# Two-layer forward pass: delta-rule recurrence, then pooled and gated mixing, with states

A Trainium2 kernel in Tile, and a series of changes to it. Each change is traced through the code, then its result is given.

The kernel runs 1088 token columns, 64 of them samples, through two layers in three blocks `BLK`. Dense projections go through `product`, which multiplies weights and activations split into `hi` and `lo` parts and accumulates in PSUM. After each half of a product `half_done` steps generator streams (`prep`, `merge`, `chain`, `rwkv_sample`, `layer_norm`), which trace their work between the dense matmuls at counts set by `PLAN`, `D` and literal yields; equal counts are served in list order. Tile derives dependencies from the traced order, PE executes in exactly that order, and the other engines may be reordered. Tagged slots such as `tm`, `pp`, `i4` and `big` limit how many tiles are live.

## The inputs

The reference program's inputs, by name, type and shape:

~~~text
x_prompt: float32 [1, 1024, 1024]
x_sample: float32 [8, 8, 1024]
state_conv: float32 [1, 8, 2, 512]
state_shift: float32 [1, 8, 1664]
state_wkv: float32 [1, 8, 8, 64, 64]
state_pool: float32 [1, 8, 15, 512]
norm_w: float32 [2, 1024]
final_norm_w: float32 [1024]
w_in_even: float32 [1, 1024, 4224]
conv_w: float32 [1, 3, 512]
shift_mu: float32 [1, 1664]
w0: float32 [1, 512]
w2: float32 [1, 64, 512]
a0: float32 [1, 512]
a2: float32 [1, 64, 512]
k_k: float32 [1, 512]
k_a: float32 [1, 512]
r_k: float32 [1, 8, 64]
gn_g: float32 [1, 512]
gn_b: float32 [1, 512]
w_out_even: float32 [1, 1024, 1024]
w_in_odd: float32 [1, 1024, 2560]
pool_w: float32 [1, 4, 128, 128]
pool_scale: float32 [1, 512]
v_ln_g: float32 [1, 512]
v_ln_b: float32 [1, 512]
spatial_w: float32 [1, 4, 128, 128]
spatial_b: float32 [1, 4, 128]
w_out_odd: float32 [1, 1024, 1024]
~~~

## The kernel

This version passes the check below. Parts that the changes do not touch are left out, as marked.

~~~python
import numpy as np
import concourse.bass as bass
import concourse.tile as tile
from concourse import mybir
F32 = mybir.dt.float32
F32R = mybir.dt.float32r
AF = mybir.ActivationFunctionType
ALU = mybir.AluOpType
AX = mybir.AxisListType
PSUM = bass.MemoryType.PSUM
DRAM = bass.MemoryType.DRAM
KT = 8
RB = 10
WB = 4
PLB = 6
NT = 1088
D = (1, 2, 4, 1)
PLAN = {"sample": 37, "prep": (22, 86, 152), "recur": (84, 156, 215)}
BLK = ((0, 320), (320, 384), (704, 384))
KAPPA = float(np.exp(-0.5))
RMS_EPS, LN_EPS, GN_EPS = 1e-6, 1e-5, 64e-5
PV = {}
_o = 0
for _n, _w in (("norm0", 8), ("norm1", 8), ("normf", 8), ("mu", 13), ("k_k", 4), ("k_a", 4), ("r_k", 4),
               ("a0", 4), ("gn_g", 4), ("gn_b", 4), ("cw0", 4), ("cw1", 4), ("cw2", 4),
               ("pscale", 4), ("ln_g", 4), ("ln_b", 4), ("w0", 4)):
    PV[_n] = (_o, _w)
    _o += _w
PV_W = _o
CS = {}
_o = 0
for _n, _w in (("ident", 128), ("mG", 128), ("mGm", 128), ("mGs", 128), ("half", 1), ("halfm", 1), ("bd", 2),
               ("bd128", 128), ("bmask", 8), ("tri128", 128), ("icnt", 64)):
    CS[_n] = (_o, _w)
    _o += _w
CS_W = _o
def constants():
    c = np.zeros((128, CS_W), np.float32)
    def put(name, a):
        o, w = CS[name]
        c[:a.shape[0], o:o + w] = a
    i = np.arange(128)
    put("ident", np.eye(128))
    j = np.arange(64)
    si, ti = (i % 64)[:, None], j[None]
# ... lines 46 to 49 left out
    put("mGs", g * np.tile(si // 8 == ti // 8, (1, 2)))
    put("half", half)
    put("halfm", np.roll(half, 64, 0))
    put("bd", (i[:, None] // 64 == np.arange(2)[None]))
    put("bd128", (i[:, None] // 64 == i[None] // 64))
    put("bmask", ((i % 64)[:, None] // 8 == np.arange(8)[None]))
    put("tri128", (i[:, None] <= i[None]))
# ... lines 57 to 62 left out
def build(nc, tc, a):
    from contextlib import ExitStack
    ctx = ExitStack()
    ctx.enter_context(tc.manual_schedule(engines={mybir.EngineType.PE}))
    def pool(name, bufs=1, space=None, es=ctx, **kw):
        if space is not None:
            kw["space"] = space
        return es.enter_context(tc.tile_pool(name=name, bufs=bufs, **kw))
    def mk(p, shape, name, bufs=1, dt=F32):
        return p.tile(list(shape), dt, name=name, tag=name, bufs=bufs)
    V, A, G, PE = nc.vector, nc.scalar, nc.gpsimd, nc.tensor
    mm, tt, stt = PE.matmul, V.tensor_tensor, V.scalar_tensor_tensor
    act = A.activation
    cpool = pool("const")
# ... lines 77 to 81 left out
    def C(name, rows=128):
        o, w = CS[name]
        return cst[:rows, o:o + w]
    def P(name, j):
        o, w = PV[name]
        return pv[:, o + j:o + j + 1]
    ident = C("ident")
    nhalf = mk(cpool, [128, 8], "nhalf")
    G.memset(nhalf, 0.5)
# ... lines 91 to 108 left out
    G.memset(onesc, 1.0)
    urgent = tc.high_priority
    ydr = {}
    x1dr = {}
    first = {}
    def weight(src):
        out = []
        for q in range(2):
            raw = mk(wpool, [128, 4, 128], "wraw", 4)
            with tc.issue_after(first["x"].pop(0) if len(first["x"]) > 1 else first["x"][0]):
                nc.sync.dma_start(raw, src[:, 4 * q:4 * q + 4, :])
            hi = mk(wpool, [128, 4, 128], "whi", WB, F32R)
            lo = mk(wpool, [128, 4, 128], "wlo", WB, F32R)
            with tc.high_priority():
                A.copy(hi, raw)
                tt(lo, raw, hi.bitcast(F32), ALU.subtract)
            out.append((hi, lo))
        return out
    streams, halves = [], [0]
    def weave(gen, at):
        streams.append([at, gen])
    def step(x):
        with tc.high_priority(tc.cur_priority - tc.cur_priority // 10 - 20):
            d = next(x[1], None)
        if d is None:
            streams.remove(x)
        else:
            x[0] += d
    def half_done():
        halves[0] += 1
        while streams and (x := min(streams, key=lambda x: x[0]))[0] <= halves[0]:
            step(x)
    def finish():
        while streams:
            step(min(streams, key=lambda x: x[0]))
    def product(ps, w, h, c0, n):
        for k in range(KT):
            wh, wl = w[k // 4]
            hh, hl = h[k]
            mm(ps, wh[:, k % 4, :], hh[:, c0:c0 + n], start=k == 0, stop=False)
            mm(ps, wh[:, k % 4, :], hl[:, c0:c0 + n], start=False, stop=False)
            mm(ps, wl[:, k % 4, :], hh[:, c0:c0 + n], start=False, stop=k == KT - 1)
            if k in (3, 7):
                half_done()
    def split_to(hi, lo, x):
        A.copy(hi, x)
        tt(lo, x, hi.bitcast(F32), ALU.subtract)
    def token_rstd(acc, n, ms, psp, pname, pb=2):
        ng = (n + 127) // 128
        ss = mk(psp, [128, 512], pname, pb)
        for g in range(ng):
            t = min(128, n - 128 * g)
            mm(ss[:t, g:g + 1], acc[:, 128 * g:128 * g + t], onesc[:, 0:1], start=True, stop=True)
        for g, k, t in ((0, n // 128, 128), (n // 128, 1, n % 128)):
            if t:
                V.tensor_scalar(ms[:t, g:g + k], ss[:t, g:g + k], 1.0 / 1024, RMS_EPS, ALU.mult, ALU.add)
                G.tensor_tensor(ms[:t, g:g + k], ms[:t, g:g + k], nhalf[:t, 0:k], ALU.pow)
    def spread_rstd(ms, n, sp, psp, pname, dname="d", rstd=None, pb=2):
        ng = (n + 127) // 128
        rx = mk(sp, [128, 384], dname, 1).rearrange("p (g t) -> p g t", g=3)
        rt = mk(psp, [128, 512], pname, pb)
        for g, k, t in ((0, n // 128, 128), (n // 128, 1, n % 128)):
            if t:
                V.tensor_copy(rx[:t, g:g + k, :], ms[:t, g:g + k].unsqueeze(2).broadcast_to([t, k, 128]))
        for g in range(ng):
            t = min(128, n - 128 * g)
            PE.transpose(rt[:, 128 * g:128 * g + t], rx[:t, g, :], ident[:t, :t])
        if rstd is None:
            rstd = mk(sp, [128, 384], "rms_r", 1)
        A.copy(rstd[:, :n], rt[:, :n])
        return rstd
    l0, l0r = ExitStack(), ExitStack()
    ring = pool("ring", es=l0r, side="right")
    ev = pool("ev", es=l0r, side="right")
    units = pool("units", es=l0)
    rw = pool("rw", es=l0)
    pc = pool("pc", 4, space=PSUM, es=l0)
    spare = [1, 0, 0]
    def psum_d(n):
        t = mk(pc, [128, 512], "pp", 4) if spare and spare.pop() else mk(pd, [128, 512], "dn", 2)
        return t[:, :n]
    wa2 = mk(cpool, [128, 512], "wa2")
# ... lines 191 to 230 left out
        def rstd():
            token_rstd(acc, n, B.ms0, pc, "pp", 4)
            yield 1
            spread_rstd(B.ms0, n, ev, pc, "pp", "d", XTs[2].rearrange("p a b -> p (a b)"), 4)
            B.rstd = XTs[2].rearrange("p a b -> p (a b)")[:, :n]
            B.rstd2 = XTs[1].rearrange("p a b -> p (a b)")[:, :n]
            act(B.rstd2, B.rstd, AF.Square)
# ... lines 238 to 252 left out
    def rms_token(B):
        B.ms0 = mk(ev, [128, 4], "rms_m", 2)
        token_rstd(B.acc, B.n, B.ms0, pd, "dn")
    def rms_spread(B):
        B.rstd = spread_rstd(B.ms0, B.n, ev, pd, "dn")
# ... lines 258 to 273 left out
    def shift_product(B, j, h):
        w = weight(a["win0"][16 + j])
        ps = psum_d(B.n)
        product(ps, w, h, 0, B.n)
        return ps
# ... lines 279 to 299 left out
    def shifted(B, j, ps, out):
        with urgent():
            q, d = shift_tile(B, j, ps)
            stt(out, d[:, :B.n], P("mu", j), q[:, 1:1 + B.n], ALU.mult, ALU.add)
# ... lines 304 to 322 left out
    def in_proj_bz(B, h):
        n = B.n
        B.sz = mk(dr, [128, 4, 384], f"zd{B.i}")
        for p in range(4):
            w = weight(a["win0"][29 + p])
            ps = psum_d(n)
            product(ps, w, h, 0, n)
            z = mk(ev, [128, 384], "yst", 2)
            if B.i == 0:
                tt(z[:, :n], ps, B.rstd, ALU.mult)
            act(z[:, :n], z[:, :n] if B.i == 0 else ps, AF.Silu)
            nc.sync.dma_start(B.sz[:, p, :n], z[:, :n])
# ... lines 335 to 339 left out
        def part(t):
            w = weight(a["win0"][t])
            ps = psum_d(n)
            product(ps, w, h, 0, n)
            return ps
# ... lines 345 to 394 left out
    G.memset(go_on8[:, ::8], 0.0)
    def tmp(name="tm", bufs=3):
        return mk(rw, [128, 512], name, bufs)
    def pp():
        return mk(pc, [128, 512], "pp", 4)
    def big4(name="iv"):
        return mk(rw, [128, 32, 32], name, 2)
    def v3(x, n=4):
        return x.rearrange("p (a b) -> p a b", a=n)
    def of_half(x, e, how="(p e) s t -> e s p t"):
        return x.rearrange(how, e=2)[e]
# ... lines 406 to 419 left out
    def rwkv_prep(B, t0, T, g):
# ... lines 421 to 424 left out
        BK = B.BK[g] = mk(units, [128, 4, 2, 2, 64], "BK", 3)
        AR = B.AR[g] = mk(units, [128, 4, 2, 2, 64], "AR", 3)
        sb, sk, sa, sr = (X[:, :, 0:ng_, q, :] for X in (BK, AR) for q in (0, 1))
        def c4(x):
            return x.rearrange("p a (c s) -> p a c s", c=nc_)
# ... lines 430 to 452 left out
        def slot(e, q):
            r = slice(64 * e, 64 * e + 64)
            return r, BK[r, :, :, q ^ e, :]
        lt = tmp()
        for p in range(4):
            s = slice(p * T, (p + 1) * T)
            act(lt[:, s], lw[:, s], AF.Tanh, bias=w0h[:, p:p + 1], scale=0.5)
        V.tensor_scalar(lt[:, :4 * T], lt[:, :4 * T], 1.0, None, ALU.add)
        V.tensor_tensor_scan(lt[:, :4 * T], go_on8 if g is None else go_on, lt[:, :4 * T], 0.0, ALU.mult, ALU.add)
        Pp = mk(rw, [128, 520], "Pp", 1)[:, :4 * nc_ * (Lc + 1)].rearrange("p (a c s) -> p a c s", a=4, c=nc_)
        G.memset(Pp[:, :, :, 0:1], 1.0)
        c4p = lt[:, :4 * T].rearrange("p (a c s) -> p a c s", a=4, c=nc_)
        act(Pp[:, :, :, 1:], c4p, AF.Exp, scale=-0.5 * KAPPA)
        iP = tmp("iP", 1)[:, :4 * T].rearrange("p (a c s) -> p a c s", a=4, c=nc_)
        act(iP, c4p, AF.Exp, scale=0.5 * KAPPA)
        x = tmp()
        A.copy(v3(x[:T], 8), rna[:T].unsqueeze(2).broadcast_to([T, 8, 64]))
        yield D[1]
        rT = pp()
        for p in range(4):
            PE.transpose(rT[:, p * T:(p + 1) * T], x[:T, p * 128:(p + 1) * 128], ident[:T, :T])
        kkn = tmp("kkn", 1)[:, :4 * T]
        for p in range(4):
            stt(v3(kkn)[:, p, :], rT[:, p * T:(p + 1) * T], kkn_[:, p:p + 1], B.KS[:, p, cols], ALU.mult, ALU.mult)
        kv4 = kkn.rearrange("p (a c s) -> p a c s", a=4, c=nc_)
        kp = tmp()[:, :4 * T]
        for p in range(4):
            s = slice(p * T, (p + 1) * T)
            act(kp[:, s], ta[:, s], AF.Identity, scale=kah[:, p:p + 1], bias=kah1[:, p:p + 1])
        tt(v3(kp), v3(kp), B.KS[:, :, cols], ALU.mult)
        stt(ta, ta, 1.0, kkn, ALU.add, ALU.mult)
        def scaled(x, q):
            x = x.rearrange("p (a c s) -> p a c s", a=4, c=nc_)
            if g is None:
                tt(m4((sb, sk)[q]), x, iP, ALU.mult)
            else:
                for e in range(2):
                    r, o = slot(e, q)
                    tt(o, x[r], iP[r], ALU.mult)
        tt(m4(sa), kv4, Pp[:, :, :, 0:Lc], ALU.mult)
        scaled(ta, 0)
        scaled(kp, 1)
        tt(m4(sr), c4(B.R[:, :, cols]), Pp[:, :, :, 1:], ALU.mult)
        m = [C("mGs")] * 2 if g is None else [C("mG"), C("mGm")]
        for c in range(ng_):
            yield D[2 + c]
            ci = 4 if g is None else 2 * g + c
            gp = [pp(), pp()]
            GT = mk(rw, [128, 8, 128], "GT", 6)
            for p in range(4):
                for e in range(2):
                    r = slice(64 * e, 64 * e + 64)
                    mm(gp[e][:, p * 128:(p + 1) * 128], BK[r, p, c, :, :].rearrange("p a s -> p (a s)"),
                       AR[r, p, c, :, :].rearrange("p a s -> p (a s)"), start=True, stop=True)
            for e in range(2):
                tt(GT[:, e::2, :], v3(gp[e]), m[e].unsqueeze(1).broadcast_to([128, 4, 128]), ALU.mult)
            B.GT[ci] = GT
            i = 0 if g is None else B.i0 + ci
            if g is None:
                nc.gpsimd.dma_start(B.dl[i].rearrange("h s t -> s h t"), GT[0:64, :, 0:64])
            else:
                for e in range(2):
                    nc.gpsimd.dma_start(of_half(B.dl[i], e), GT[64 * e:64 * e + 64, e::2, 0:64])
        if g is None:
            B.PCs = mk(rw, [128, 4, 8], "PCs")
            V.tensor_copy(B.PCs, Pp[:, :, :, Lc])
        else:
            V.tensor_copy(B.PC[:, 2 * g:2 * g + 2].rearrange("k c p -> k p c"), Pp[:, :, :, Lc])
        for p in range(4):
            stt(v3(kp)[:, p, :], v3(kp)[:, p, :], P("r_k", p), B.R[:, p, cols], ALU.mult, ALU.mult)
        def tail():
            yield 1
            bon = pp()
            mm(bon[:, :4 * T], C("bd128"), kp, start=True, stop=True)
            bv = tmp()[:, :4 * T]
            tt(v3(bv), B.Vt[:, :, cols], v3(bon[:, :4 * T]), ALU.mult)
            nc.sync.dma_start(B.bon[:, :, cols], v3(bv))
            yield 1
            vps = pp()
            for p in range(4):
                PE.transpose(vps[:T, p * 128:(p + 1) * 128], B.Vt[:, p, cols], ident)
            vt = tmp()
            A.copy(vt[:T].rearrange("t (e p v) -> t p e v", e=2, p=4),
                   vps[:T].rearrange("t (p e v) -> t p e v", e=2, p=4))
            nc.sync.dma_start(B.vd[cols, :], vt[:T])
        weave(tail(), halves[0])
    def rwkv_inverse(B):
        nch, i0 = B.nch, B.i0
        n8 = nch * 8
        Q = 2 * n8
        Lb = big4()
        for (t0, T, g) in B.gl:
            lo, k = (0, 1) if g is None else (i0 + 2 * g, 2)
            for b in range(2):
                nc.gpsimd.dma_start(Lb[b * n8 + 8 * lo:b * n8 + 8 * (lo + k)],
                                    B.dl[lo:lo + k, :, 32 * b:32 * b + 32, 32 * b:32 * b + 32].rearrange(
                                        "i h s t -> (i h) s t"))
        X = big4()
        G.memset(X[:Q], 0.0)
        G.memset(X[:Q].rearrange("p a b -> p (a b)")[:, 0:1024:33], 1.0)
        prod = mk(rw, [128, 256], "prod")
        for q in range(31):
            k, r = q + 1, 31 - q
            o = X[:Q, 0:k, k:32]
            pr = prod[:Q, 0:k * r].rearrange("p (k r) -> p k r", k=k)
            tt(pr, X[:Q, 0:k, q:q + 1].broadcast_to([Q, k, r]),
               Lb[:Q, q:q + 1, k:32].broadcast_to([Q, k, r]), ALU.mult)
            tt(o, o, pr, ALU.add)
        for b in range(2):
            nc.gpsimd.dma_start(B.dl[:, :, 32 * b:32 * b + 32, 32 * b:32 * b + 32].rearrange("i h k t -> (i h) k t"),
                                X[b * n8:(b + 1) * n8])
        Xn = big4()
        V.tensor_copy(Xn[:n8], X[:n8].rearrange("p k i -> p i k"))
        B.dn = mk(dr, [nch, 8, 32, 32], f"dn{B.i}")
        nc.gpsimd.dma_start(B.dn.rearrange("i h k t -> (i h) k t"), Xn[:n8])
    def rwkv_merge(B, g):
        if g is None:
            t = B.XT[None] = XTs[2]
            nc.sync.dma_start(t[0:64], B.dl[0].rearrange("h k t -> k h t"))
            yield 1
            return
        XT = B.XT[g] = XTs[g]
        X11 = mk(rw, [128, 8, 32], "x11", 1)
        i = 2 * g + B.i0
        for e in range(2):
            nc.sync.dma_start(X11[64 * e:64 * e + 32], B.dn[i:i + 2].rearrange("i (p e) u s -> e u (i p) s", e=2)[e])
            nc.sync.dma_start(XT[64 * e:64 * e + 64], B.dl[i:i + 2].rearrange("i (p e) k t -> e k (i p) t", e=2)[e])
        yield 1
        qps = pp()
        for c in range(2):
            for p in range(4):
                j = 4 * c + p
                for e in range(2):
                    mm(qps[64 * e + 32:64 * e + 64, j * 32:j * 32 + 32],
                       B.GT[2 * g + c][64 * e:64 * e + 32, 2 * p + e, 32:64], X11[64 * e:64 * e + 32, j, :],
                       start=True, stop=True)
        qs = mk(rw, [128, 8, 32], "qs", 1)
        for e in range(2):
            r = slice(64 * e + 32, 64 * e + 64)
            A.copy(qs[r], v3(qps[r, 0:256], 8))
        yield 1
        xps = pp()
        for j in range(8):
            for e in range(2):
                r = slice(64 * e + 32, 64 * e + 64)
                mm(xps[64 * e:64 * e + 32, j * 32:j * 32 + 32], qs[r, j, :], XT[r, j, 32:64], start=True, stop=True)
        for e in range(2):
            r = slice(64 * e, 64 * e + 32)
            A.copy(XT[r, :, 32:64], v3(xps[r, 0:256], 8))
        for c in range(2):
            for e in range(2):
                r = slice(64 * e, 64 * e + 64)
                A.copy(B.GT[2 * g + c][r, e::2, 0:64], B.AR[g][r, :, c, 0, :])
    def vload(B, dst, l0_, e):
        nc.sync.dma_start(dst, B.vd[l0_:l0_ + 64, 256 * e:256 * e + 256].rearrange("s (p v) -> s p v", p=4))
    def vload2(B, dst, l0_):
        for e in range(2):
            vload(B, dst[64 * (1 - e):64 * (1 - e) + 64, :, e, :], l0_, e)
    def sample_parts(B):
        t = big4("i4").rearrange("p a b -> p (a b)")
        bkT, UV = v3(t[:, 0:512], 8), v3(t[:, 512:1024], 8)
        for e in range(2):
            vload(B, UV[64:128, e::2, :], 0, e)
        bps = pp()
        for p in range(4):
            PE.transpose(bps[:, p * 128:(p + 1) * 128], B.BK[None][:, p, 0, :, :].rearrange("p a s -> p (a s)"), ident)
        A.mul(bkT, v3(bps, 8), C("half"))
        return bkT, UV
    def chunk_parts(B, g, c):
        t = big4("i4").rearrange("p a b -> p (a b)")
        bkT, UV = (t[:, q:q + 512].rearrange("s (p e k) -> s p e k", p=4, e=2) for q in (0, 512))
        vload2(B, UV, B.gl[g + B.i0][0] + 64 * c)
        bps = [pp(), pp()]
        for p in range(4):
            for e in range(2):
                r = slice(64 * e, 64 * e + 64)
                PE.transpose(bps[e][:, p * 64:(p + 1) * 64], B.BK[g][r, p, c, :, :].rearrange("p a s -> p (a s)"),
                             ident[r, r])
        for e in range(2):
            A.mul(bkT[:, :, e, :], v3(bps[e][:, 0:256]), C("halfm" if e else "half"))
        return bkT, UV
    def group_norm(yp, T):
        y3 = v3(yp[:T], 8)
        sm = mk(rw, [128, 8], "gsm", 1)
        V.tensor_reduce(sm[:T], y3, AX.X, ALU.add)
        V.tensor_scalar(sm[:T], sm[:T], 1.0 / 64, None, ALU.mult)
        yc = tmp("yc", 2)
        yc3 = v3(yc[:T], 8)
        tt(yc3, y3, sm[:T].unsqueeze(2).broadcast_to([T, 8, 64]), ALU.subtract)
        sq = tmp("iP", 1)
        act(sq[:T], yc[:T], AF.Square)
        vs = mk(rw, [128, 8], "gvs", 1)
        V.tensor_reduce(vs[:T], v3(sq[:T], 8), AX.X, ALU.add)
        V.tensor_scalar(vs[:T], vs[:T], 1.0 / 64, GN_EPS, ALU.mult, ALU.add)
        G.tensor_tensor(vs[:T], vs[:T], nhalf[:T], ALU.pow)
        tt(yc3, yc3, vs[:T].unsqueeze(2).broadcast_to([T, 8, 64]), ALU.mult)
        return yc
    def group_out(B, yc, t0, T):
        bz = tmp()[:, :4 * T]
        nc.sync.dma_start(v3(bz), B.bon[:, :, t0:t0 + T])
        z = tmp()[:, :4 * T]
        nc.sync.dma_start(v3(z), B.sz[:, :, t0:t0 + T])
        ft = pp()
        if T == 64:
            for p in range(4):
                PE.transpose(ft[:, p * T:(p + 1) * T], yc[:T, p * 128:(p + 1) * 128], ident[:T, :T])
        else:
            for c in range(2):
                for p in range(4):
                    for e in range(2):
                        r, q = slice(64 * e, 64 * e + 64), p * T + 64 * c
                        j = (4 * c + p) * 64
                        mm(ft[r, q:q + 64], yc[r, j:j + 64], ident[r, r], start=True, stop=True)
        y = tmp("iP", 1)[:, :4 * T]
        for p in range(4):
            s = slice(p * T, (p + 1) * T)
            act(y[:, s], ft[:, s], AF.Identity, scale=P("gn_g", p), bias=P("gn_b", p))
        tt(y, y, bz, ALU.add)
        tt(y, y, z, ALU.mult)
        nc.sync.dma_start(B.yr[:, :, t0:t0 + T], v3(y))
    def rwkv_chunk(B, g, c, parts, yps):
        l0_ = B.gl[g + B.i0][0] + 64 * c
        XT, AR, GT = B.XT[g], B.AR[g], B.GT[2 * g + c]
        bkT, UV = parts
        SV = state["SV"]
        half = [slice(0, 64), slice(64, 128)]
        heads = [(p, e) for p in range(4) for e in range(2)]
        if SV is None:
            SV = mk(rw, [128, 4, 2, 64], "SV", 2)
            for e in range(2):
                G.memset(SV[half[e], :, e, :], 0.0)
        if (g, c) == (0, 0):
            vload2(B, SV, l0_)
        def cols(p, q=0):
            return slice(q + 64 * p, q + 64 * p + 64)
        rps = mk(pc, [128, 512], "pch", 1)
        for p, e in heads:
            mm(rps[half[e], cols(p)], GT[:, 2 * p + e, 0:64], SV[:, p, e, :], start=True, stop=True)
        RH = mk(rw, [128, 4, 64], "RH", 1)
        A.copy(RH, v3(rps[:, 0:256]))
        for p, e in heads:
            mm(yps[half[e], cols(p, 256 * c)], AR[half[e], p, c, 1, :], SV[half[e], p, e, :],
               start=p == 0, stop=False, skip_group_check=True)
        yield 1
        ups = mk(pc, [128, 512], "pch", 1)
        for p, e in heads:
            mm(ups[half[e], cols(p)], XT[half[e], 4 * c + p, :], RH[half[e], p, :], start=True, stop=True)
        for e in range(2):
            A.copy(UV[half[e], :, e, :], v3(ups[half[e], 0:256]))
        yield 1
        sps = mk(pc, [128, 512], "pch", 1)
        for p, e in heads:
            mm(sps[half[e], cols(p)], bkT[:, p, e, :], UV[:, p, e, :], start=True, stop=True)
        for p, e in heads:
            mm(yps[half[e], cols(p, 256 * c)], GT[:, 2 * p + e, 64:128], UV[:, p, e, :], start=False, stop=True,
               skip_group_check=True)
        yield 1
        SVn = mk(rw, [128, 4, 2, 64], "SV", 2)
        last = (g, c) == (B.ng - 1, 1)
        for e in range(2):
            s3 = v3(sps[half[e], 0:256])
            tt(s3, s3, SV[half[e], :, e, :], ALU.add)
            tt(SVn[half[e], :, e, :], s3, B.PC[half[e], 2 * g + c, :].unsqueeze(2).broadcast_to([64, 4, 64]), ALU.mult)
        if not last:
            vload2(B, SVn, l0_ + 64)
        elif B.i == 2:
            for e in range(2):
                nc.sync.dma_start(of_half(a["wkvp"], e, "k (p e) v -> e k p v"), SVn[half[e], :, e, :])
        state["SV"] = SVn
    def rwkv_sample(B):
        GT, AR = B.GT[4], B.AR[None]
        def s0(p):
            t = tmp()
            nc.sync.dma_start(t, a["wkv"][2 * p:2 * p + 2].rearrange("e k b v -> (e k) (b v)"))
            return v3(t, 8)
        ab = mk(rw, [128, 8, 128], "GT", 6).rearrange("k (p e) (q t) -> k p e q t", e=2, q=2)
        G.memset(ab, 0.0)
        for e in range(2):
            A.copy(ab[64 * e:64 * e + 64, :, e], AR[64 * e:64 * e + 64, :, 0])
        ra = [pp(), pp()]
        ra = [x.rearrange("v (p b e q t) -> v p b e q t", p=2, b=4, e=2, q=2) for x in ra]
        for p in range(4):
            yield 1
            S0 = s0(p)
            for b in range(4):
                mm(ra[p // 2][:, p % 2, b], S0[:, 2 * b:2 * b + 2, :].rearrange("k b v -> k (b v)"),
                   ab[:, p, :, :, 16 * b:16 * b + 16], start=True, stop=True)
        yield 1
        r1 = v3(tmp(), 8)
        ys = mk(rw, [128, 4, 64], "RH", 1)
        for u in range(2):
            for o in range(2):
                v, t = slice(64 * o, 64 * o + 64), slice(8 * o, 8 * o + 8)
                for e in range(2):
                    x = ra[u][v, :, :, e, :, t]
                    A.copy(r1[0:64, 4 * u + e:4 * u + 4:2].rearrange("v p (b t) -> v p b t", b=4)[:, :, :, t],
                           x[:, :, :, 0, :])
                    A.copy(ys[64 * e:64 * e + 64, 2 * u:2 * u + 2].rearrange("v p (b t) -> v p b t", b=4)[:, :, :, t],
                           x[:, :, :, 1, :])
        yield 1
        bkT, UV = sample_parts(B)
        G.memset(UV[0:64], 0.0)
        yield 1
        rq = pp()
        for hd in range(8):
            o = rq[0:64, hd * 64:hd * 64 + 64]
            mm(o, r1[0:64, hd, :], ident[0:64, 0:64], start=True, stop=False)
            mm(o, GT[:, hd, 0:64], UV[:, hd, :], start=False, stop=True)
        yield 1
        r2 = v3(tmp(), 8)
        A.copy(r2[0:64], v3(rq[0:64], 8))
        yield max(1, PLAN["recur"][0] - halves[0])
        for _ in rwkv_merge(B, None):
            yield 1
        up = pp()
        XT = B.XT[None]
        for hd in range(8):
            mm(up[0:64, hd * 64:hd * 64 + 64], XT[0:64, hd, :], r2[0:64, hd, :], start=True, stop=True)
        A.copy(UV[0:64], v3(up[0:64], 8))
        yield 1
        yps = pp()
        for hd in range(8):
            p, e = divmod(hd, 2)
            mm(yps[64 * e:64 * e + 64, p * 64:p * 64 + 64], UV[:, hd, :], GT[:, hd, 64:128], start=True, stop=True)
        tt(ys, v3(yps[:, 0:256]), ys, ALU.add)
        yield 1
        yt = pp()
        for p in range(4):
            PE.transpose(yt[0:64, p * 128:(p + 1) * 128], ys[:, p, :], ident)
        yc = group_norm(yt, 64)
        for p in range(4):
            S0 = s0(p)
            exs = [tmp(), tmp()]
            for e in range(2):
                tt(v3(exs[e], 8), UV[:, 2 * p + e:2 * p + e + 1, :].broadcast_to([128, 8, 64]),
                   C("bmask").unsqueeze(2).broadcast_to([128, 8, 64]), ALU.mult)
            yield 1
            sp = pp()
            for e in range(2):
                mm(sp[64 * e:64 * e + 64], bkT[:, 2 * p + e, :], exs[e], start=True, stop=True)
            tt(S0, v3(sp, 8), S0, ALU.add)
            tt(S0, S0, B.PCs[:, p, :].unsqueeze(2).broadcast_to([128, 8, 64]), ALU.mult)
            nc.sync.dma_start(a["wkvs"][2 * p:2 * p + 2].rearrange("e k b v -> (e k) b v"), S0)
        yield 1
        group_out(B, yc, 0, 64)
    def out_proj0(B, norms={}):
        n = B.n
        c0 = BLK[B.i][0]
        h = []
        for k in range(KT):
            x = mk(ev, [128, 384], *(("x", 6) if B.i == 0 else ("ma", 3)))
            nc.sync.dma_start(x[:, :n], ydr[(B.i, k)][:, :n])
            hi = mk(ring, [128, 384], "hi", RB, F32R)
            lo = mk(ring, [128, 384], "lo", RB, F32R)
            split_to(hi[:, :n], lo[:, :n], x[:, :n])
            h.append((hi, lo))
        acc = None
        for t in range(8):
            if t in norms:
                norm1(norms[t])
            w = weight(a["wout0"][t])
            ps = psum_d(n)
            product(ps, w, h, 0, n)
            if t == 0:
                late_rstd(pd, "dn")
            x = mk(ev, [128, 384], "x", 6)
            nc.sync.dma_start(x[:, :n], a["xT"][t, :, c0:c0 + n])
            with urgent():
                tt(x[:, :n], ps, x[:, :n], ALU.add)
                if t == 0:
                    acc = mk(cpool, [128, 384], "acc")
                    act(acc[:, :n], x[:, :n], AF.Square)
                else:
                    sq = mk(ev, [128, 384], "d", 1)
                    act(sq[:, :n], x[:, :n], AF.Square)
                    tt(acc[:, :n], acc[:, :n], sq[:, :n], ALU.add)
            xd = mk(dr, [128, 384], f"xd{B.i}_{t}")
            nc.sync.dma_start(xd[:, :n], x[:, :n])
            x1dr[(B.i, t)] = xd
        late.append((B, acc))
    late = []
    def late_rstd(psp, pname, pb=2):
        while late:
            B, acc = late.pop()
            B.ms = mk(cpool, [128, 4], f"ms1_{B.i}")
            with urgent():
                token_rstd(acc, B.n, B.ms, psp, pname, pb)
    Bs = []
    for i in range(3):
        B = Blk()
        B.i, (B.c0, B.n) = i, BLK[i]
        Bs.append(B)
    hs = []
    def rwkv_in(B):
        in_proj_qkv(B, hs[B.i])
        in_proj_bz(B, hs[B.i])
    def recur(B):
        merged = [0]
        B.done = 0
        def merge():
            for t0, T, g in B.gl:
                if g is not None:
                    yield from rwkv_merge(B, g)
                    merged[0] += 1
                    yield 1
        def chain():
            while not merged[0]:
                yield 1
            if B.i == 0:
                yield 6
            parts, last = chunk_parts(B, 0, 0), None
            for g in range(B.ng):
                while merged[0] <= g:
                    yield 1
                yps = mk(pc, [128, 512], "py", 1)
                for c in range(2):
                    nx = None
                    if (g, c) != (B.ng - 1, 1):
                        nx = chunk_parts(B, g + c, 1 - c)
                    yield from rwkv_chunk(B, g, c, parts, yps)
                    yield 1
                    if last is not None:
                        group_out(B, *last)
                        last = None
                    parts = nx
                last = group_norm(yps, 128), B.gl[g + B.i0][0], 128
                B.done += 1
                yield 1
            yield 5
            group_out(B, *last)
            for p in range(4):
                ydr[(B.i, 4 + p)] = B.yr[:, p, :]
        return merge(), chain()
    def prep(B, before=None):
        rwkv_begin(B)
        for q, x in enumerate(B.gl):
            while before is not None and before.done < min(q + 1, before.ng):
                yield 1
            yield from rwkv_prep(B, *x)
            yield 1
        rwkv_inverse(B)
    b0, b1, b2 = Bs
    hs.append(raw_h(b0))
    for p in range(4):
        V.tensor_scalar(kkbd[:, p, :], C("bd"), kk2[:, p:p + 1], None, ALU.mult)
    weave(rwkv_sample(b0), PLAN["sample"])
    for B, before in ((b0, None), (b1, b0), (b2, b1)):
        weave(prep(B, before), PLAN["prep"][B.i])
        for x in recur(B):
            weave(x, PLAN["recur"][B.i])
    rwkv_in(b0)
    rms_stat(b1)
# ... lines 905 to 929 left out
    def pairs(B):
        return [(mk(hp, [128, B.n], f"hi{B.i}", 8, F32R), mk(hp, [128, B.n], f"lo{B.i}", 8, F32R)) for k in range(KT)]
    h1 = [pairs(B) for B in Bs]
    def norm1(B):
        n, c0 = B.n, B.c0
        r = spread_rstd(B.ms, n, hp, pl, "pl", "rx", pb=PLB)
        for k in range(KT):
            x = mk(hp, [128, 384], "xn", 3)
            nc.sync.dma_start(x[:, :n], x1dr[(B.i, k)][:, :n])
            stt(x[:, :n], x[:, :n], P("norm1", k), r[:, :n], ALU.mult, ALU.mult)
            split_to(*h1[B.i][k], x[:, :n])
# ... lines 941 to 966 left out
    def dense1(src, h, evac, bs=None):
        w = weight(src)
        for B in bs or Bs:
            ps = psum_d(B.n)
            product(ps, w, h[B.i], 0, B.n)
            with urgent():
                evac(B, ps)
    def big():
        return mk(e1p, [128, NT], "big", 10)
    vt = [big() for g in range(4)]
    def v_in(gs, bs):
        for g in gs:
            dense1(a["win1"][12 + g], h1, lambda B, ps: A.copy(vt[g][:, B.c0:B.c0 + B.n], ps), bs)
    v_in((0,), (b0,))
    late_rstd(pl, "pl", PLB)
    v_in((0,), (b1,))
    with urgent():
        norm1(b2)
    v_in((1,2), (b0, b1))
    v_in((0, 1,2), (b2,))
    v_in((3,), Bs)
    ps = mk(pl, [128, 512], "pl", None)
    mm(ps, ones, ws.rearrange("p g t -> p (g t)"), start=True, stop=True)
    for g in range(4):
        stt(cb[:, g, :], ps[:, g * 128:(g + 1) * 128], P("ln_b", g), cb[:, g, :], ALU.mult, ALU.add)
    ps = mk(pl, [128, 512], "pl", None)
    mm(ps[:, 0:256], ones[0:64], wss.rearrange("p g t -> p (g t)"), start=True, stop=True)
    for g in range(4):
        stt(cbs[:, g, :], ps[:, g * 64:(g + 1) * 64], P("ln_b", g), cbs[:, g, :], ALU.mult, ALU.add)
    MX = [big() for g in range(4)]
    def ln_a(ti):
        T, c0 = (64, 0) if ti == 0 else (128, 64 + 128 * (ti - 1))
        ps = mk(pl, [128, 512], "pl", None)
        for g in range(4):
            PE.transpose(ps[:T, g * 128:(g + 1) * 128], vt[g][:, c0:c0 + T], ident)
        st6 = mk(e1p, [128, 6], "st6", 4)
        V.bn_stats(st6[:T], ps[:T])
# ... lines 1004 to 1009 left out
        if ti == 0:
            vn = mk(e1p, [64, 512], "vn")
            tt(vn, vh[:64], lng, ALU.mult)
            tt(vn, vn, lnb, ALU.add)
            nc.sync.dma_start(a["vout"], vn)
        return T, c0, vh
    def ln_b(T, c0, vh):
        mp = mk(pl, [128, 512], "pl", None)
        for g in range(4):
            rhs = wss[:, g, :] if T == 64 else ws[:, g, :]
            mm(mp[:, g * T:(g + 1) * T], vh[:T, g * 128:(g + 1) * 128], rhs, start=True, stop=True)
        for g in range(4):
            c = cbs if T == 64 else cb
            stt(MX[g][:, c0:c0 + T], mp[:, g * T:(g + 1) * T], P("ln_g", g), c[:, g, :], ALU.mult, ALU.add)
    def layer_norm():
        last = []
        for q in range(6):
            nx = [ln_a(ti) for ti in range(2 * q, min(2 * q + 2, 9))]
            for x in last:
                ln_b(*x)
            last = nx
            yield 2
    y1, yhl = [], {}
    plo = mk(e1p, [128, 4, 9, 15], "plo")
    def pool_in(g):
        cz = big()
        dense1(a["win1"][4 + g], h1, lambda B, ps: act(cz[:, B.c0:B.c0 + B.n], ps, AF.Silu))
        ep = mk(e1p, [128, 15 + 1024], "ep", 1)
        es = mk(e1p, [128, 8, 23], "es", 1)
        G.memset(ep[:, 0:15], 0.0)
        G.tensor_copy(es[:, :, 0:15], plst[:, g])
        def evp(B, ps):
            if B.i == 0:
                A.copy(es[:, :, 15:23], ps[:, 0:64].rearrange("p (b t) -> p b t", b=8))
                A.copy(ep[:, 15:15 + 256], ps[:, 64:320])
            else:
                A.copy(ep[:, 15 + B.c0 - 64:15 + B.c0 - 64 + B.n], ps)
        dense1(a["win1"][g], h1, evp)
        return cz, ep, es
    def windows(g, ep, es):
        G.tensor_copy(plo[:, g, 0:8, :], es[:, :, 8:23])
        G.tensor_copy(plo[:, g, 8, :], ep[:, 1024:1039])
        wp, wsm = ep, es
        for lv in range(g + 1):
            d = 1 << lv
            f = 2 * d - 1
            w2_ = mk(e1p, [128, 15 + 1024], "wp", 2)
            tt(w2_[:, f:], wp[:, f:], wp[:, f - d:1039 - d], ALU.add)
            s2_ = mk(e1p, [128, 8, 23], "wsm", 2)
            tt(s2_[:, :, f:], wsm[:, :, f:], wsm[:, :, f - d:23 - d], ALU.add)
            wp, wsm = w2_, s2_
        w = 2 << g
        pl_ = big()
        stt(pl_[:, 64:], wp[:, 15:], 1.0 / w, ep[:, 15:], ALU.mult, ALU.subtract)
        t16 = mk(e1p, [128, 16], "t16", 1)
        o = CS["icnt"][0] + 16 * g
        tt(t16, wp[:, 15:31], cst[:, o:o + 16], ALU.mult)
        tt(pl_[:, 64:80], t16, ep[:, 15:31], ALU.subtract)
        stt(pl_[:, 0:64].rearrange("p (b t) -> p b t", b=8), wsm[:, :, 15:], 1.0 / w, es[:, :, 15:],
            ALU.mult, ALU.subtract)
        return pl_
    def pool_out(g, cz, pl_):
        yc = big()
        y1.append(yc)
        for B in Bs:
            ps = mk(pl, [128, 512], "pl", None)[:, :B.n]
            mm(ps, pw[:, g, :], pl_[:, B.c0:B.c0 + B.n], start=True, stop=True)
            s = slice(B.c0, B.c0 + B.n)
            stt(yc[:, s], ps, P("pscale", g), cz[:, s], ALU.mult, ALU.mult)
    last = None
    weave(layer_norm(), halves[0] + 1)
    for g in range(4):
        cz, ep, es = pool_in(g)
        if last:
            pool_out(*last)
        last = g, cz, windows(g, ep, es)
    for g in range(4):
        def evz(B, ps):
            z = mk(e1p, [128, 384], "dz", 2)
            act(z[:, :B.n], ps, AF.Silu)
            tt(MX[g][:, B.c0:B.c0 + B.n], MX[g][:, B.c0:B.c0 + B.n], z[:, :B.n], ALU.mult)
        dense1(a["win1"][16 + g], h1, evz)
        def evu(B, ps):
            s = slice(B.c0, B.c0 + B.n)
            tt(MX[g][:, s], ps, MX[g][:, s], ALU.mult)
            if g == 3:
                yhl[B.i] = pairs(B)
                for k in range(KT):
                    split_to(*yhl[B.i][k], y1[k][:, s])
        if g == 0:
            pool_out(*last)
        y1.append(MX[g])
        dense1(a["win1"][8 + g], h1, evu, (b1, b2, b0))
    nc.scalar.dma_start(a["plout"], plo)
    x2 = [big() for t in range(8)]
    accs = [mk(e1p, [128, 384], f"acc2_{i}") for i in range(3)]
    def evo(t, B, ps):
        x = mk(e1p, [128, 384], "x1s", 2)
        nc.sync.dma_start(x[:, :B.n], x1dr[(B.i, t)][:, :B.n])
        xx = x2[t][:, B.c0:B.c0 + B.n]
        tt(xx, ps, x[:, :B.n], ALU.add)
        acc = accs[B.i]
        if t == 0:
            act(acc[:, :B.n], xx, AF.Square)
        else:
            sq = mk(e1p, [128, 384], "sq1", 2)
            act(sq[:, :B.n], xx, AF.Square)
            tt(acc[:, :B.n], acc[:, :B.n], sq[:, :B.n], ALU.add)
    def final_token(B):
        B.msf = mk(e1p, [128, 4], "rms_m", 2)
        token_rstd(accs[B.i], B.n, B.msf, pl, "pl", PLB)
    def final(B):
        r = spread_rstd(B.msf, B.n, hp, pl, "pl", "rx", pb=PLB)
        s = slice(B.c0, B.c0 + B.n)
        for k in range(KT):
            y = x2[k][:, s]
            stt(y, y, P("normf", k), r[:, :B.n], ALU.mult, ALU.mult)
            nc.sync.dma_start(a["yT"][k, :, s], y)
    for t in range(8):
        dense1(a["wout1"][t], yhl, lambda B, ps: evo(t, B, ps), (b1, b2))
# ... lines 1130 to 1140 left out
OUTS = {
# ... lines 1142 to 1150 left out
    def wt(w):
        ct = w.shape[1] // 128
        return w.reshape(8, 128, ct, 128).transpose(2, 1, 0, 3)
# ... lines 1154 to 1192 left out
def kernel(**inputs):
    import concourse.bacc as bacc
    from concourse.bass_utils import run_bass_kernel_spmd as run
    nc = bacc.Bacc("TRN2", target_bir_lowering=False, num_devices=1)
    arrays = layout(inputs)
    aps = {k: nc.dram_tensor(k, v.shape, F32, kind="ExternalInput").ap() for k, v in arrays.items()}
    for k, s in OUTS.items():
        aps[k] = nc.dram_tensor(k, s, F32, kind="ExternalOutput").ap()
    with tile.TileContext(nc) as tc:
        build(nc, tc, aps)
    r = run(nc, [arrays], core_ids=[0])
    return results(r.results[0])
~~~

## The check

Each version is built for the chip and then run in the instruction-level simulator with its race detector on. The run must end, and the outputs must be finite and agree with the reference within bounds. A version can fail by a data race (a PSUM bank conflict among them), a semaphore race, a deadlock, NaN or inf, wrong values, a read of memory that it has not written, or a refusal by the build. The simulator fills memory that was never written with NaN and refuses most reads of bytes that still belong to an earlier tile. Tile gives a tile its slot at its first write; tiles of one tag take their slots in the order in which the code first writes them, while other ready work may be reordered; a deadlock over slots is found when the kernel is built.

## Change 1, to the kernel above

~~~diff
--- before.py
+++ after.py
@@ -14,8 +14,9 @@
 WB = 4
 PLB = 6
 NT = 1088
-D = (1, 2, 4, 1)
-PLAN = {"sample": 37, "prep": (22, 86, 152), "recur": (84, 156, 215)}
+AHEAD = 6000
+D = (1, 3, 5, 1)
+PLAN = {"sample": 62, "prep": (27, 93, 159), "recur": (81, 148, 213)}
 BLK = ((0, 320), (320, 384), (704, 384))
 KAPPA = float(np.exp(-0.5))
 RMS_EPS, LN_EPS, GN_EPS = 1e-6, 1e-5, 64e-5
@@ -128,7 +129,7 @@
     def weave(gen, at):
         streams.append([at, gen])
     def step(x):
-        with tc.high_priority(tc.cur_priority - tc.cur_priority // 10 - 20):
+        with tc.high_priority(AHEAD):
             d = next(x[1], None)
         if d is None:
             streams.remove(x)
@@ -520,22 +521,19 @@
             V.tensor_copy(B.PC[:, 2 * g:2 * g + 2].rearrange("k c p -> k p c"), Pp[:, :, :, Lc])
         for p in range(4):
             stt(v3(kp)[:, p, :], v3(kp)[:, p, :], P("r_k", p), B.R[:, p, cols], ALU.mult, ALU.mult)
-        def tail():
-            yield 1
-            bon = pp()
-            mm(bon[:, :4 * T], C("bd128"), kp, start=True, stop=True)
-            bv = tmp()[:, :4 * T]
-            tt(v3(bv), B.Vt[:, :, cols], v3(bon[:, :4 * T]), ALU.mult)
-            nc.sync.dma_start(B.bon[:, :, cols], v3(bv))
-            yield 1
-            vps = pp()
-            for p in range(4):
-                PE.transpose(vps[:T, p * 128:(p + 1) * 128], B.Vt[:, p, cols], ident)
-            vt = tmp()
-            A.copy(vt[:T].rearrange("t (e p v) -> t p e v", e=2, p=4),
-                   vps[:T].rearrange("t (p e v) -> t p e v", e=2, p=4))
-            nc.sync.dma_start(B.vd[cols, :], vt[:T])
-        weave(tail(), halves[0])
+        yield 1
+        vps = pp()
+        for p in range(4):
+            PE.transpose(vps[:T, p * 128:(p + 1) * 128], B.Vt[:, p, cols], ident)
+        vt = tmp()
+        A.copy(vt[:T].rearrange("t (e p v) -> t p e v", e=2, p=4), vps[:T].rearrange("t (p e v) -> t p e v", e=2, p=4))
+        nc.sync.dma_start(B.vd[cols, :], vt[:T])
+        yield 1
+        bon = pp()
+        mm(bon[:, :4 * T], C("bd128"), kp, start=True, stop=True)
+        bv = tmp()[:, :4 * T]
+        tt(v3(bv), B.Vt[:, :, cols], v3(bon[:, :4 * T]), ALU.mult)
+        nc.sync.dma_start(B.bon[:, :, cols], v3(bv))
     def rwkv_inverse(B):
         nch, i0 = B.nch, B.i0
         n8 = nch * 8
@@ -739,7 +737,7 @@
                    ab[:, p, :, :, 16 * b:16 * b + 16], start=True, stop=True)
         yield 1
         r1 = v3(tmp(), 8)
-        ys = mk(rw, [128, 4, 64], "RH", 1)
+        ys = v3(mk(rw, [128, 256], "prod"))
         for u in range(2):
             for o in range(2):
                 v, t = slice(64 * o, 64 * o + 64), slice(8 * o, 8 * o + 8)
@@ -761,7 +759,6 @@
         yield 1
         r2 = v3(tmp(), 8)
         A.copy(r2[0:64], v3(rq[0:64], 8))
-        yield max(1, PLAN["recur"][0] - halves[0])
         for _ in rwkv_merge(B, None):
             yield 1
         up = pp()
@@ -780,21 +777,22 @@
         for p in range(4):
             PE.transpose(yt[0:64, p * 128:(p + 1) * 128], ys[:, p, :], ident)
         yc = group_norm(yt, 64)
-        for p in range(4):
+        for _ in range(6):
+            yield 1
+        group_out(B, yc, 0, 64)
+        for p in range(4):
+            yield 1
             S0 = s0(p)
+            sp = pp()
             exs = [tmp(), tmp()]
             for e in range(2):
                 tt(v3(exs[e], 8), UV[:, 2 * p + e:2 * p + e + 1, :].broadcast_to([128, 8, 64]),
                    C("bmask").unsqueeze(2).broadcast_to([128, 8, 64]), ALU.mult)
-            yield 1
-            sp = pp()
             for e in range(2):
                 mm(sp[64 * e:64 * e + 64], bkT[:, 2 * p + e, :], exs[e], start=True, stop=True)
             tt(S0, v3(sp, 8), S0, ALU.add)
             tt(S0, S0, B.PCs[:, p, :].unsqueeze(2).broadcast_to([128, 8, 64]), ALU.mult)
             nc.sync.dma_start(a["wkvs"][2 * p:2 * p + 2].rearrange("e k b v -> (e k) b v"), S0)
-        yield 1
-        group_out(B, yc, 0, 64)
     def out_proj0(B, norms={}):
         n = B.n
         c0 = BLK[B.i][0]
@@ -858,8 +856,6 @@
         def chain():
             while not merged[0]:
                 yield 1
-            if B.i == 0:
-                yield 6
             parts, last = chunk_parts(B, 0, 0), None
             for g in range(B.ng):
                 while merged[0] <= g:
@@ -878,7 +874,8 @@
                 last = group_norm(yps, 128), B.gl[g + B.i0][0], 128
                 B.done += 1
                 yield 1
-            yield 5
+            for _ in range(3):
+                yield 1
             group_out(B, *last)
             for p in range(4):
                 ydr[(B.i, 4 + p)] = B.yr[:, p, :]
@@ -1084,6 +1081,8 @@
             pool_out(*last)
         last = g, cz, windows(g, ep, es)
     for g in range(4):
+        if g == 0:
+            pool_out(*last)
         def evz(B, ps):
             z = mk(e1p, [128, 384], "dz", 2)
             act(z[:, :B.n], ps, AF.Silu)
@@ -1096,8 +1095,6 @@
                 yhl[B.i] = pairs(B)
                 for k in range(KT):
                     split_to(*yhl[B.i][k], y1[k][:, s])
-        if g == 0:
-            pool_out(*last)
         y1.append(MX[g])
         dense1(a["win1"][8 + g], h1, evu, (b1, b2, b0))
     nc.scalar.dma_start(a["plout"], plo)
~~~

The change gives `tc.high_priority` a fixed `AHEAD`, retimes the streams, inlines `tail`, moves `ys` to tag `prod`, drops the sample's wait, and reorders `group_out` and `pool_out`. Two things are to be checked: whether `rwkv_inverse(b0)` is traced before `rwkv_sample` writes `ys` and merges `B.dl`, and whether the three `tm` slots suffice in PE order while `kp` is held across the inlined yields.

Three `rwkv_prep` calls precede `rwkv_inverse(b0)`. Each spends `D[1]` and `D[2]`, 3 + 5, two inlined yields and `prep`'s own `yield 1`; chunk groups add `D[3]`. With `D[0]` counted in every call that is 12 + 13 + 13, so from 27 the inverse is traced by half 65. The sample starts at 62, multiplies `S0` in four steps, writes `ys` at 67 and loads `B.dl[0]` at 70. So `prod` passes from the inverse to `ys`, and the load reads inverted blocks. `AHEAD` changes priorities, not this order.

`kp` keeps one `tm` slot until `bon`. In that span of `b0` the prep writes only `vt`, and the sample only `S0`, whose matmuls stand in the same step; `r1` and `r2` follow the last `bon`. `S0` and both `exs` fill three slots at 80 to 83, are read in their own step, and the prep of `b1` starts at 93. The sample's last `i4` read, `sp` at 83, stands before the chain's `chunk_parts` of 83 in list order. None of these slots waits for PE work queued behind its taker.

`pool_out` still runs once per tile, ahead of every `MX` in `y1`.

Verdict: it passes the check.

Result: the version passed the check.

## Change 2, to the kernel above

~~~diff
--- before.py
+++ after.py
@@ -14,8 +14,8 @@
 WB = 4
 PLB = 6
 NT = 1088
-D = (1, 2, 4, 1)
-PLAN = {"sample": 37, "prep": (22, 86, 152), "recur": (84, 156, 215)}
+D = (1, 2, 5, 1)
+PLAN = {"sample": 34, "prep": (14, 84, 142), "recur": (84, 158, 217)}
 BLK = ((0, 320), (320, 384), (704, 384))
 KAPPA = float(np.exp(-0.5))
 RMS_EPS, LN_EPS, GN_EPS = 1e-6, 1e-5, 64e-5
~~~

The change raises one entry of `D` and moves the starting points in `PLAN` for the sample, all three preps and the last two recurrences. Two things are to be checked: whether `in_proj_qkv` has written every slice that `rwkv_begin` and `rwkv_prep` read when they are stepped, and whether the `tm` slots suffice while `rwkv_sample` holds `r2` until `PLAN["recur"][0]`.

`mu` has 13 columns, so `in_proj_qkv` runs thirteen products, each counting two halves: four fill `B.KS`, four `B.R`, four `B.Vt`, and one feeds the decay. `half_done` is called inside `product`, so an odd or even count in product m, from the third on, finds m − 1 evacuated. The prep of `b0` starts at 14; `D[0] + D[1]` is 3, and at half 17 it traces `tt(m4(sr), c4(B.R[:, :, cols]), Pp[:, :, :, 1:], ALU.mult)`. Half 17 lies in the ninth product, with eight evacuated.

That step also reads all of `B.KS` and the decay result, so together with the four slices of `B.R` it needs nine products. At least one of these slices, one of `B.R` if it comes last of the nine, is written only after the read in program order, and the read finds memory without a value.

`r2` is written at 42, eight steps after 34, and holds one of three `tm` slots until `up` at 85. `kp` holds one until `bon`, and `bv` and `vt` go through the third, drained by DMA. The slots are enough; the unwritten slice decides.

Verdict: it reads memory that it has not written, or goes out of bounds.

Result: the version read memory that it had not written, or went out of bounds.

~~~text
RuntimeError: Attempt to read data for sbuf tensor R_299 (id: 74) accessed memory that's partially uninitialized
~~~

## Change 3, to the kernel above

~~~diff
--- before.py
+++ after.py
@@ -15,7 +15,7 @@
 PLB = 6
 NT = 1088
 D = (1, 2, 4, 1)
-PLAN = {"sample": 37, "prep": (22, 86, 152), "recur": (84, 156, 215)}
+PLAN = {"sample": 37, "prep": (18, 84, 149), "recur": (84, 156, 215)}
 BLK = ((0, 320), (320, 384), (704, 384))
 KAPPA = float(np.exp(-0.5))
 RMS_EPS, LN_EPS, GN_EPS = 1e-6, 1e-5, 64e-5
~~~

The change starts the three `prep` streams a few half products earlier and leaves the rest of `PLAN` as it was. Two things are to be checked: whether `B.KS`, `B.R` and `B.Vt` of each block are written in program order before `rwkv_prep` reads them, and whether the `pp` and `tm` slots can always be released while `rwkv_sample` holds `ra`, `r1` and `r2` beside `prep(b0)`.

Thirteen columns of `mu` make thirteen products in `in_proj_qkv`, two halves each: four slices each for `B.KS`, `B.R` and `B.Vt`, one product for the decay. Each is evacuated only after its second `half_done` returns. The prep of `b0` starts at 18. `D[0] + D[1]` brings it to 21, where `B.KS` and `B.R` are read with ten products evacuated against the nine that they and the decay need. `D[2]` adds 4, so the sample group's Gram step and `weave(tail(), halves[0])` are traced at 25.

`tail` yields 1 and at 26 traces `tt(v3(bv), B.Vt[:, :, cols], v3(bon[:, :4 * T]), ALU.mult)`. Half 26 is the second half of product thirteen, still inside `product`: twelve are evacuated, and `B.Vt` is read whole. All thirteen products are needed by then, so at least one slice, of `B.Vt` if it comes last, is written after its read in program order.

The sample starts at 37. `ra` keeps two of four `pp` slots until the copies at 42, `r1` is read by `rq` at 44, and `r2`, from 45, holds one `tm` slot beside `bv` and `vt`. Those slots turn over; the early read decides.

Verdict: it reads memory that it has not written, or goes out of bounds.

Result: the version read memory that it had not written, or went out of bounds.

~~~text
RuntimeError: Attempt to read data for sbuf tensor V_300 (id: 75) accessed memory that's partially uninitialized
~~~

## Change 4, on top of change 1

~~~diff
--- before.py
+++ after.py
@@ -14,9 +14,8 @@
 WB = 4
 PLB = 6
 NT = 1088
-AHEAD = 6000
 D = (1, 3, 5, 1)
-PLAN = {"sample": 62, "prep": (27, 93, 159), "recur": (81, 148, 213)}
+PLAN = {"sample": 62, "prep": (27, 93, 159), "recur": (81, 156, 222)}
 BLK = ((0, 320), (320, 384), (704, 384))
 KAPPA = float(np.exp(-0.5))
 RMS_EPS, LN_EPS, GN_EPS = 1e-6, 1e-5, 64e-5
@@ -129,7 +128,7 @@
     def weave(gen, at):
         streams.append([at, gen])
     def step(x):
-        with tc.high_priority(AHEAD):
+        with tc.high_priority(tc.cur_priority - tc.cur_priority // 10 - 20):
             d = next(x[1], None)
         if d is None:
             streams.remove(x)
@@ -737,7 +736,7 @@
                    ab[:, p, :, :, 16 * b:16 * b + 16], start=True, stop=True)
         yield 1
         r1 = v3(tmp(), 8)
-        ys = v3(mk(rw, [128, 256], "prod"))
+        ys = mk(rw, [128, 4, 64], "RH", 1)
         for u in range(2):
             for o in range(2):
                 v, t = slice(64 * o, 64 * o + 64), slice(8 * o, 8 * o + 8)
~~~

The change removes `AHEAD`, returns `step` to the priority computed from `tc.cur_priority`, starts the last two recurrences later, and puts `ys` back in tag `RH`. Two things are to be checked: whether the last read of `ys` is traced before `rwkv_chunk` first writes its `RH`, and whether `rwkv_inverse(b2)`, gated by `b1.done`, is traced before `rwkv_merge` reads `B.dn`.

The sample starts at 62, spends 63 to 66 on `S0`, writes `ys` at 67 and reads it last at 73, in `PE.transpose(yt[0:64, p * 128:(p + 1) * 128], ys[:, p, :], ident)`. `rwkv_merge` of `b0` takes 81, 82 and 83; the chain sees `merged[0]` at 83 and there writes its first `RH`. The single `RH` slot is released by PE work ten halves ahead. The sample's last `i4` read is also at 83, and its stream stands before the chain in `streams`.

The chain of `b1` starts at 158. A chunk takes four halves and a group nine, so `done` becomes 1, 2 and 3 at 166, 175 and 184. `prep(b2)` waits from 159 to 166. With `D[0]` counted, a call takes 1 + 3 + 5 + 1, two inlined yields and `yield 1`: 13. The calls start at 166, 179 and 192, each past its gate, and the inverse follows by 205. `rwkv_merge` first reads `B.dn` at 222.

The priority formula changes scheduling of ready work only, never the traced order.

Verdict: it passes the check.

Result: the version passed the check.

## Change 5, to the kernel above

This one passes the check and is taken as given; later changes start from it.

~~~diff
--- before.py
+++ after.py
@@ -15,7 +15,7 @@
 PLB = 6
 NT = 1088
 D = (1, 2, 4, 1)
-PLAN = {"sample": 37, "prep": (22, 86, 152), "recur": (84, 156, 215)}
+PLAN = {"sample": 37, "prep": (19, 84, 152), "recur": (84, 156, 215)}
 BLK = ((0, 320), (320, 384), (704, 384))
 KAPPA = float(np.exp(-0.5))
 RMS_EPS, LN_EPS, GN_EPS = 1e-6, 1e-5, 64e-5
~~~

## Change 6, on top of change 5

~~~diff
--- before.py
+++ after.py
@@ -780,14 +780,17 @@
         for p in range(4):
             PE.transpose(yt[0:64, p * 128:(p + 1) * 128], ys[:, p, :], ident)
         yc = group_norm(yt, 64)
-        for p in range(4):
+        for _ in range(6):
+            yield 1
+        group_out(B, yc, 0, 64)
+        for p in range(4):
+            yield 1
             S0 = s0(p)
+            sp = pp()
             exs = [tmp(), tmp()]
             for e in range(2):
                 tt(v3(exs[e], 8), UV[:, 2 * p + e:2 * p + e + 1, :].broadcast_to([128, 8, 64]),
                    C("bmask").unsqueeze(2).broadcast_to([128, 8, 64]), ALU.mult)
-            yield 1
-            sp = pp()
             for e in range(2):
                 mm(sp[64 * e:64 * e + 64], bkT[:, 2 * p + e, :], exs[e], start=True, stop=True)
             tt(S0, v3(sp, 8), S0, ALU.add)
~~~

The change adds six yields and a `group_out` call ahead of the sample's `wkvs` loop, and moves the loop's yield and `sp` ahead of its `exs`. Two things are to be checked: whether the sample's `i4` tile can be released while `chunk_parts` of `b0` waits for a slot, and whether `yc` holds the sample's values at every `group_out` call in `rwkv_sample`.

The sample resumes at 84, runs `group_norm` at 87, `group_out` at 93, and its four `sp` passes at 94 to 97, so its `i4` is last read at 97. The chain sees `merged[0]` at 86, waits six, and at 92 takes the second `i4` slot and asks for a third tile. That third tile's transposes write `pp`; only its `A.mul` and loads wait. The first chunk's `sps` and `yps` matmuls at 94 release the second slot, which the third tile takes.

The fourth tile, asked for at 96, waits for the sample's slot. Its `bps` pair leaves two `pp` slots, enough for `sp` at 97, and the sample stands before the chain in `streams`. Nothing ahead of that `sp` needs the fourth tile, so the slot is released.

`group_out` now runs at 93 and, from the old ending, at 98. `yc` has two slots; the chain's first `group_norm` comes at 100 and takes the other. `group_out` changes none of `yc`, `B.bon` and `B.sz`, so the second call stores the same values in `B.yr` again.

Verdict: it passes the check.

Result: the version passed the check.
